# A change to a kernel

A Trainium2 kernel in raw Bass. Each change is traced through the code before it is run; then its result is given, and at the end why.

## The inputs

From the reference program:

~~~python
D_MODEL = 1024
BATCH = 1
SEQ = 256
DEPTH = 1
HEAD_DIM = 64
DILATED_GROUPS = ((128, 1), (512, 4), (2048, 16))
N_DIL = len(DILATED_GROUPS)
HEADS_PER_GROUP = 8
N_ATTN_HEADS = N_DIL * HEADS_PER_GROUP
ATTN_WIDTH = N_ATTN_HEADS * HEAD_DIM
ATTN_OUT_WIDTH = HEADS_PER_GROUP * HEAD_DIM
ATTN_BLOCK = 128
N_REL_BUCKETS = 32
REL_MAX_DISTANCE = 2048
D_INNER = 2 * D_MODEL
SSM_HEAD_DIM = 64
N_SSM_HEADS = D_INNER // SSM_HEAD_DIM
N_SSM_GROUPS = 4
HEADS_PER_SSM_GROUP = N_SSM_HEADS // N_SSM_GROUPS
D_STATE = 128
CONV_WIDTH = 4
SSD_CHUNK = 128
XBC_WIDTH = D_INNER + 2 * N_SSM_GROUPS * D_STATE
N_BRANCHES = 2
D_FF = -(-8 * D_MODEL // (3 * 256)) * 256
IN_PROJ_WIDTH = 3 * ATTN_WIDTH + D_INNER + XBC_WIDTH + N_SSM_HEADS + N_BRANCHES * D_MODEL
EPS = 1e-6
DEPTH_2 = 4
GRID_W = 64
CTX_LEN = 256
N_MIXERS = 3
D_FF_2 = 4 * D_MODEL
GLA_HEADS = 4
GLA_KEY_DIM = D_MODEL // 2
GLA_VAL_DIM = D_MODEL
GLA_DK = GLA_KEY_DIM // GLA_HEADS
GLA_DV = GLA_VAL_DIM // GLA_HEADS
def setup_inputs(seed=0):
    out = dict(first_inputs(seed))
    for name, value in second_inputs(seed + 1).items():
        if name != "x":
            out[name + "_2"] = value
    return out
def setup_inputs(seed=0):
    import zlib
    import numpy as np
    out = dict(_drawn_inputs(seed))
    spreads = {}
    factors = {'norm1_w': 2.782,
     'conv_b': 3.427,
     'ssm_norm_w': 4.72,
     'norm2_w': 3.795,
     'g_norm_mix_2': 5.091,
     'g_norm_mlp_2': 3.401,
     'gla_b_g_2': 4.261,
     'gla_g_head_2': 8.0,
     'conv_b_pw1_2': 43.289,
     'conv_b_dw_2': 37.326,
     'conv_ln_g_2': 43.538,
     'conv_ln_b_2': 178.795,
     'conv_b_pw2_2': 64.0,
     'attn_g_q_2': 28.379,
     'attn_g_k_2': 25.991,
     'd_skip': 2.9}
    for name, (base, spread) in spreads.items():
        noise = np.random.default_rng([zlib.crc32(name.encode()), seed]).standard_normal(out[name].shape)
        drawn = base * np.exp(spread * noise) if base else spread * noise
        out[name] = __import__('jax').numpy.asarray(drawn.astype(out[name].dtype))
    for name, factor in factors.items():
        out[name] = (out[name] * factor).astype(out[name].dtype)
    return out
~~~

## The kernel

This version passes the check below. Parts that the changes do not touch are left out, as marked.

~~~python
from contextlib import ExitStack
import numpy as np
import concourse.bass as bass
from concourse import mybir
F32 = mybir.dt.float32
F32R = mybir.dt.float32r
ALU = mybir.AluOpType
ACT = mybir.ActivationFunctionType
AX = mybir.AxisListType
P = 128
D = 1024
KC = D // P
S = 256
T2 = 2 * S
# ... lines 15 to 18 left out
SPL = 2
MODU = 24
GAPM = 6
# ... lines 22 to 37 left out
LAYERS = 4
FF2 = 4 * D
GH = 4
# ... lines 41 to 47 left out
def layout(items):
    at, n = {}, 0
    for name, w in items:
        at[name] = (n, w)
# ... lines 52 to 109 left out
        self.eng, self.sems, self.n = eng, sems, {}
    def value(self, key):
        return self.n.get(key, 0)
    def next(self, name, k=1, key=None):
        key = key or "w " + name
        self.n[key] = self.n.get(key, 0) + k
        return self.sems[name], self.value(key)
    def made(self, name, k=1):
        self.n["m " + name] = self.n.get("m " + name, 0) + k
        return self.sems[name], k
# ... lines 120 to 139 left out
def unit_plan():
    u = []
    def run(what, n):
        u.extend((what, k) for k in range(n))
# ... lines 144 to 173 left out
            run((("mlp_out", i), p), 4)
# ... lines 175 to 186 stand in the diff
        return [(what[0][1] + 2, m) for m in range(GAPM)]
    if k == 3 and what in (("gla_out", 0), "pw2", "att_out"):
        return [((("gla_out", 0), "pw2", "att_out").index(what) + 1, m) for m in range(GAPM, 2 * GAPM)]
    return []
def mod_beside(what, k):
    if what in ("q", "k", "v"):
        return 0, ("q", "k", "v").index(what) * 6 + k
    if what == "xbc" and k < 6:
        return 0, 18 + k
    if isinstance(what, tuple) and isinstance(what[0], tuple) and what[0][1] < LAYERS - 1 and what[1] < 2:
        (kind, layer), p = what
        n = 8 * p + (4 if kind == "mlp_out" else 0) + k
        if n < MODU - 2 * GAPM:
            return layer + 1, 2 * GAPM + n
    return None
# ... lines 202 to 207 left out
def places(ring):
    split = [p for p, (what, k) in enumerate(ring) if not is_mod(what)]
    plain = [p for p, (what, k) in enumerate(ring) if is_mod(what)]
    at = {}
    for n, p in enumerate(split):
        what, k = ring[p]
# ... lines 214 to 218 left out
def place(nc, ctx):
    b = Buffers()
    def sb(stack, name, shape, dt=F32):
        return stack.enter_context(nc.sbuf_tensor(name, shape, dt))
# ... lines 223 to 225 left out
    b.whi = [sb(ctx, f"whi{i}", [P, KC, UC], F32R) for i in range(SPL)]
    b.wlo = [sb(ctx, f"wlo{i}", [P, KC, UC], F32R) for i in range(SPL)]
    b.x = sb(ctx, "x", [P, KC, T2])
    b.part = [sb(ctx, f"part{i}", [P, T2]) for i in range(4)]
    b.rstd = sb(ctx, "rstd", [P, T2])
    b.cond = sb(ctx, "cond", [P, KC, 32])
    b.modrow = sb(ctx, "modrow", [P, UC])
    b.mod = [sb(ctx, f"mod{i}", [P, 2 * MODC]) for i in range(2)]
# ... lines 234 to 237 left out
        b.xn1 = [sb(one, f"xn1{n}", [P, KC, S], F32R) for n in ("hi", "lo")]
# ... lines 239 to 268 left out
    b.xn = [sb(ctx, f"xn{n}", [P, KC, T2], F32R) for n in ("hi", "lo")]
# ... lines 270 to 296 left out
    b.bank = [ctx.enter_context(nc.psum_tensor(f"bank{i}", [P, 512], F32)) for i in range(8)]
# ... lines 298 to 321 left out
def turned_keys(b, h, d):
    return b.gqk[:, GH + h, :].rearrange("p (a t) -> p a t", t=P) if d else b.kdt0[h % 2][:]
def asked(i):
    return S if i == LAYERS - 1 else T2
def decay_buffers(b, h, d):
    if (h, d) == (0, 1):
        return [b.silu[:, KC - 1 - n, :] for n in range(5)]
# ... lines 329 to 334 stand in the diff
def loads(nc, b, dram, R, sp):
# ... lines 336 to 340 left out
    wall, ring = dram["wall"], dram["ring"]
    split, plain, at = places(ring)
    for pos in range(len(ring)):
        if pos >= RAW:
# ... lines 345 to 347 left out
            else:
                sp.wait_ge(R.sems["lo_ready"], split.index(before) + 1)
# ... lines 350 to 364 left out
def products(nc, b, R, pe, ring):
    mm = nc.tensor.matmul
    g = {"chunks": 0, "unit": 0, "norms": 0, "mods": 0}
    split, plain, at = places(ring)
    bank = b.bank
    cst = lambda name: b.cst[:, CST[name][0]:CST[name][0] + CST[name][1]]
    ident, ones, tri = cst("ident"), cst("ones"), cst("tri")
    def three(out, w, x, first, last):
        (wh, wl), (xh, xl) = w, x
        mm(out, wh, xh, start=first, stop=False)
        mm(out, wh, xl, start=False, stop=False)
        return mm(out, wl, xh, start=False, stop=last)
    def unit(x, t, kc=KC, k0=0, tokens_out=False, fresh=False, single=False,
             between=None):
        s = g["unit"] % SPL
        pe.wait_ge(*R.next("lo_ready"))
        for c in range(1 if single else 2):
            both = 2 if single else 1
            if g["chunks"] >= 4:
                pe.wait_ge(*R.next("chunk_taken", both))
            out = bank[2 * s + c]
            if not tokens_out:
                for k in range(kc):
                    if fresh and c == 0:
                        pe.wait_ge(*R.next("part_lo"))
                    last = three(out[:, 0:t], [w[s][:, k, c * P:(c + 1) * P] for w in (b.whi, b.wlo)],
                                 [h[:, k0 + k, 0:t] for h in x], k == 0, k == kc - 1)
            else:
                tiles = t // P // 2
                for a in range(tiles):
                    o = (c * tiles + a) * P
                    for k in range(kc):
                        last = three(out[:, a * UC:(a + 1) * UC], [h[:, k0 + k, o:o + P] for h in x],
                                     [w[s][:, k, :] for w in (b.whi, b.wlo)], k == 0, k == kc - 1)
            last.then_inc(*R.made("chunk_ready", both))
            g["chunks"] += both
# ... lines 401 to 406 stand in the diff
        for c in range(2):
            R.next("chunk_taken")
            pe.wait_ge(R.sems["chunk_taken"], g["chunks"] - 1)
            for k in range(KC):
                last = three(bank[2 + c][:, 0:t], [w[s][:, k, c * P:(c + 1) * P] for w in (b.whi, b.wlo)],
                             [h[:, k, 0:t] for h in x], k == 0, k == KC - 1)
                if k == KC - 1:
                    last.then_inc(*R.made("chunk_ready"))
# ... lines 415 to 418 left out
    def mods(layer, n, bank_of_sums, first):
        for _ in range(n):
            m = g["mods"]
            pos = plain[m]
            assert ring[pos] == (("mod", layer), m - MODU * layer)
            w = b.raw[pos % RAW]
            if m == 0:
                pe.wait_ge(R.sems["cond_ready"], 1)
            if m > MODU * layer + first:
                mod_sums(m - 1, layer, bank_of_sums, 0)
            pe.wait_ge(R.sems[f"raw_loaded{pos % RAW}"], 16 * (pos // RAW + 1))
            for kk in range(KC):
                strip = 32 * (kk % 4)
                last = mm(bank_of_sums[strip:strip + 32, 0:UC], b.cond[:, kk, :], w[:, kk, :],
                          start=(kk < 4), stop=(kk >= 4))
            last.then_inc(*R.made("mod_rows"))
            g["mods"] += 1
    def mod_sums(m, layer, bank_of_sums, first):
        pe.wait_ge(R.sems["mod_rows_taken"], m + 1)
        for c in range(2):
# ... lines 439 to 448 stand in the diff
            if mod:
# ... lines 450 to 461 stand in the diff
    for c in range(KC):
# ... lines 463 to 466 left out
    stage(6, b.xn1, S, fresh=True)
# ... lines 468 to 471 left out
        last = mm(bank[(4, 6, 7)[gr]][0:GROUP_HEADS, 0:384], b.relb[:, gr * GROUP_HEADS:(gr + 1) * GROUP_HEADS],
                  b.rel[:, 0:384], start=True, stop=True)
    last.then_inc(*R.made("rel_rows"))
    stage(6, b.xn1, S)
    stage(6, b.xn1, S, tokens_out=True)
    pe.wait_ge(R.sems["chunk_taken"], 2 * at["z"])
    pe.wait_ge(R.sems["mod_taken"], 1)
    def beside(before):
        for k in range(8):
            s = g["unit"] % SPL
            pe.wait_ge(*R.next("lo_ready"))
            for c in range(2):
                if k:
                    pe.wait_ge(R.sems["fill_taken"], before + 2 * k + c - 1)
                for r in range(KC):
                    last = three(bank[2 + c][:, 0:S], [w[s][:, r, c * P:(c + 1) * P] for w in (b.whi, b.wlo)],
                                 [h[:, r, 0:S] for h in b.xn1], r == 0, r == KC - 1)
                    if r == KC - 1:
                        last.then_inc(*R.made("chunk_ready"))
# ... lines 491 to 496 left out
        for _ in range(n):
# ... lines 498 to 513 left out
    def values(n):
        j, qt = PAIRS[n]
        pe.wait_ge(R.sems["turned_taken"], sum(len(turned_groups(q)) for _, q in PAIRS[:n + 1]))
# ... lines 517 to 526 left out
    def turn(n):
        j, qt = PAIRS[n]
        for group in turned_groups(qt):
            m = R.value("m turned_ready")
            if m >= 2:
                pe.wait_ge(R.sems["turned_taken"], m - 1)
            for i, (odd, gr, kt) in enumerate(group):
                pe.wait_ge(R.sems["diag_ready"], 2 * n + odd + 1)
                last = mm(bank[m % 2][:, i * P:(i + 1) * P], b.logits[n % 2][:, odd, gr, kt * P:(kt + 1) * P],
                          diagonal_of(b, n, odd), start=True, stop=True)
            last.then_inc(*R.made("turned_ready"))
# ... lines 538 to 553 left out
    stage(4, b.ao, S, kc=4, fresh=True)
    stage(12, b.xn1, S)
    stage(1, b.xn1, S, tokens_out=True)
    pe.wait_ge(R.sems["chunk_taken"], 2 * at["gates"])
# ... lines 558 to 606 left out
        last = mm(bank[6][:, ct * 64 + 32:ct * 64 + 64], ones, b.dt[:, 2, ct, :], start=True, stop=True)
    last.then_inc(*R.made("sums_ready"))
    for gr in range(SSM_G):
        last = nc.tensor.transpose(bank[7][:, gr * P:(gr + 1) * P], b.bc[:, gr, 0:P], ident)
# ... lines 611 to 640 left out
    stage(1, b.big, S, fresh=True)
    group_sum(3)
    stage(3, b.big, S)
# ... lines 644 to 651 stand in the diff
        last_layer = i == LAYERS - 1
        gate_bank, turn_bank, o_bank = bank[4], bank[5], bank[6:8]
# ... lines 654 to 674 left out
        def turn(h, c, tiles, out):
            for tt in tiles:
                last = nc.tensor.transpose(out[:, tt * P:(tt + 1) * P], b.go[:, tt, c * P:(c + 1) * P], ident)
            last.then_inc(*R.made("ot_ready"))
        def first_gates(k):
            if k < 2:
                gate_input(0, k)
# ... lines 682 to 691 stand in the diff
            pass
        pe.wait_ge(R.sems["chunk_taken"], 2 * at[("gla_r", i // 3)])
        CHUNK = ((4, 5, 6, 7, 0, 1, 2, 3), (7, 6, 5, 4, 3, 2, 1, 0))
        for h in range(GH):
            ahead = h + 1 < GH
            beside = slow_unit(b.xn, t) if ahead else iter(())
# ... lines 698 to 701 left out
            for s in range(8):
# ... lines 703 to 708 left out
                if with_o:
                    if s == 0 and h:
                        pe.wait_ge(*R.next("o_taken"))
# ... lines 712 to 726 left out
                if h and s in (1, 2):
                    if s == 1:
                        pe.wait_ge(*R.next("o_taken"))
                    else:
                        pe.wait_ge(*R.next("ot_taken"))
                    turn(h - 1, s - 1, range(t // P), turn_bank)
                if ahead and s in (3, 7):
                    if h and s == 3:
                        pe.wait_ge(*R.next("ot_taken"))
                    weights(h + 1, s // 4)
                if not ahead and not last_layer and s in (5, 6):
                    if s == 5:
                        pe.wait_ge(*R.next("o_taken"))
                        pe.wait_ge(*R.next("ot_taken"))
                    turn(h, s - 5, range(2, 4), (turn_bank, gate_bank)[s - 5])
                next(beside, None)
                if ahead and s == 3:
# ... lines 744 to 756 stand in the diff
            pe.wait_ge(*R.next("tapw_ready"))
# ... lines 758 to 771 left out
        def join_before(k):
            if k >= 2:
                join(k - 2)
# ... lines 775 to 781 stand in the diff
        pe.wait_ge(*R.next("mean_summed", KC - 2))
# ... lines 783 to 787 left out
        for c in range(KC):
# ... lines 789 to 795 stand in the diff
                pe.wait_ge(*R.next("head_squares"))
# ... lines 797 to 809 left out
        def heads_before(u):
# ... lines 811 to 824 left out
        def turn(n):
            tiles = 4 if PAIR_STEPS[n][1] < 2 else 2
            for odd in range(2):
                pe.wait_ge(*R.next("diag_ready"))
                if n:
                    pe.wait_ge(*R.next("turned_taken"))
                for i in range(tiles):
                    last = mm(bank[TURNED_BANKS[odd]][:, i * P:(i + 1) * P],
                              b.prob[n % 2][odd][:, i * P:(i + 1) * P], b.diag[n % 2][odd][:], start=True, stop=True)
                last.then_inc(*R.made("turned_ready"))
        def values(n):
# ... lines 836 to 838 left out
            if n % 4 == 0 and j >= 2:
                pe.wait_ge(R.sems["part_lo"], parts_before + j - 1)
            for i, kt in enumerate(tiles):
                for odd in range(2):
                    base = HD * odd
                    last = mm(bank[VALUE_BANKS[j % 2]][base:base + HD, qt * P:(qt + 1) * P],
# ... lines 845 to 851 stand in the diff
        scores(0)
# ... lines 853 to 860 left out
        for n in range(len(PAIR_STEPS)):
            if n + 2 < len(PAIR_STEPS):
                scores(n + 2)
            turn(n)
            if n:
                values(n - 1)
        R.next("turned_taken", 2)
# ... lines 868 to 893 stand in the diff
    g = {"unit": 0, "taken": 0, "part": 0}
    blocks, plain, at = places(ring)
    bank = b.bank
    def tables():
        nc.scalar.preload_act_table_set("natural_log_exp_and_others")
    def split():
        u = g["unit"]
        pos = blocks[u]
        act.wait_ge(R.sems[f"raw_loaded{pos % RAW}"], 16 * (pos // RAW + 1))
        if u >= SPL:
            act.wait_ge(*R.next("chunk_ready", 2, "hl_free"))
        nc.scalar.copy(b.whi[u % SPL][:], b.raw[pos % RAW][:]).then_inc(*R.made("hi_ready"))
        g["unit"] += 1
    def part(dst, src=None, width=None, by_chunk=None):
# ... lines 908 to 910 left out
            act.wait_ge(R.sems["chunk_taken"], by_chunk)
        src = b.part[g["part"] % 4][:, 0:width] if src is None else src
        nc.scalar.copy(dst, src).then_inc(*R.made("part_hi"))
        g["part"] += 1
    def chunk():
# ... lines 916 to 924 stand in the diff
            else:
                body(k)
            g["taken"] += 1
    def bank_of(c):
        return bank[2 * (g["taken"] % SPL) + c]
# ... lines 930 to 933 left out
    def squares(src, t, n=KC):
        act.wait_ge(*R.next("norm_input"))
        act.wait_ge(R.sems["part_lo"], R.value("m part_hi"))
        for c in range(n):
            square(c, src(c), t)
    def taken_squares(t):
        def body(k):
            for c in range(2):
                R.n["evac"] += 1
# ... lines 943 to 951 stand in the diff
        fn(b.rstd[:, 0:t], bank[4][:, 0:t], ACT.Ln, bias=b.small[:, 63:64], scale=1.0 / width) \
            .then_inc(*R.made("stat_read"))
        act.wait_ge(*R.own("stat_read"))
# ... lines 955 to 960 stand in the diff
    act.wait_ge(R.sems["x_loaded"], 16)
# ... lines 962 to 974 left out
    def z_column(c):
        chunk()
        nc.scalar.copy(b.z[:, 2 * (g["taken"] - at["z"]) + c, :], bank[2 + c][:, 0:S]).then_inc(*R.made("fill_taken"))
# ... lines 978 to 1091 left out
    def branches(k):
        R.n["evac"] += 2
        for c in range(2):
            if k < 4:
                gate = gates_of(b, 2 * k + c)
                fn(gate, gate, ACT.Sigmoid).then_inc(*R.made("gate_ready"))
            else:
# ... lines 1099 to 1117 stand in the diff
            p = b.part[g["part"] % 4]
            for s in range(t // S):
                o, sc, sh = s * S, 2 * (which * KC + c) + s, 2 * (3 * which * KC + c) + s
                fn(p[:, o:o + S], p[:, o:o + S], ACT.Identity, scale=b.modg[i % 2][:, sc:sc + 1],
                   bias=b.mod[i % 2][:, sh:sh + 1]).then_inc(*R.made("act_step"))
            act.wait_ge(*R.own("act_step"))
            nc.scalar.copy(b.xn[0][:, c, 0:t], p[:, 0:t]).then_inc(*R.made("part_hi"))
            g["part"] += 1
    def wide_gates(t):
        def body(k):
# ... lines 1128 to 1132 left out
    def gla(i, t):
        last_layer = i == LAYERS - 1
# ... lines 1135 to 1142 left out
        def decays(h, d):
# ... lines 1144 to 1146 left out
            fn(enb[:, 0:asked(i)], cum[:, 0:asked(i)], ACT.Exp, scale=-1.0 / 16).then_inc(*R.made("expb_ready"))
# ... lines 1148 to 1153 left out
        def output_norm(h, half):
            act.wait_ge(*R.next("o_ready"))
            at = 4 * h + 2 * half
            for tt in range(2):
                fn(b.modrow[:], bank[6 + half][:, tt * DV:(tt + 1) * DV], ACT.Square,
                   accum_out=b.small[:, at + tt:at + tt + 1]).then_inc(*R.made("act_step"))
# ... lines 1160 to 1168 left out
        def gated_parts(c, n, waits):
            for fc in range(c, c + n):
                act.wait_ge(*R.next("ot_taken", waits if fc == c else 1))
                nc.scalar.copy(b.xn[0][:, fc, 0:t], b.silu[:, fc, 0:t]).then_inc(*R.made("part_hi"))
# ... lines 1173 to 1179 left out
        def beside_v(k):
# ... lines 1181 to 1187 stand in the diff
        output_gate(0, 0)
        output_gate(0, 1)
        g["taken"] += 1
        for h in range(GH):
            ahead = h + 1 < GH
            tables()
            if h:
                output_norm(h - 1, 0)
            if ahead:
                log_gate(h + 1, 0)
# ... lines 1198 to 1203 stand in the diff
            if ahead:
# ... lines 1205 to 1209 left out
                split()
                g["taken"] += 1
            else:
# ... lines 1213 to 1219 stand in the diff
                base(k - 2)
# ... lines 1221 to 1231 left out
        def base(k):
# ... lines 1233 to 1241 stand in the diff
        act.wait_ge(R.sems["part_lo"], R.value("m part_hi"))
# ... lines 1243 to 1249 left out
        for c in range(KC):
            act.wait_ge(*R.next("ln_ready"))
            if c >= 4:
                act.wait_ge(R.sems["part_lo"], R.value("m part_hi") + (-3))
            src = b.part[g["part"] % 4]
            fn(src[:], b.dw[:, c, :], ACT.Silu, bias=b.vec[:, VEC["ln_b"][0] + c:VEC["ln_b"][0] + c + 1]) \
                .then_inc(*R.made("act_step"))
# ... lines 1257 to 1263 stand in the diff
                act.wait_ge(*R.next("heads_summed"))
# ... lines 1265 to 1270 left out
        def head_squares(u):
            if u:
                head_rstd(u - 1)
            for n, c in enumerate(HEADS_OF_BLOCK[u]):
                R.n["evac"] += 1
                act.wait_ge(R.sems["chunk_taken"], R.value("evac"))
                fn(b.part[n][:], b.aqk[:, c, :], ACT.Square).then_inc(*R.made("head_squares"))
# ... lines 1278 to 1287 left out
        def diagonal(n):
            act.wait_ge(*R.next("recip_ready"))
            o = CST["ident"][0]
            for odd in range(2):
# ... lines 1292 to 1298 stand in the diff
        for n in range(len(PAIR_STEPS)):
            exponent(n)
            diagonal(n)
            if n >= 5 and n % 4 == 1:
                part(b.xn[0][:, n // 4 - 1, :], width=T2)
        part(b.xn[0][:, KC - 1, :], width=T2)
        R.next("qn_ready", 2)
        stage(4, taken_squares(T2))
    for i in range(LAYERS):
# ... lines 1308 to 1322 left out
        def hidden(k):
# ... lines 1324 to 1327 left out
            for c in range(2):
# ... lines 1329 to 1335 stand in the diff
    g = {"part": 0}
    split, plain, at = places(ring)
    def part(hi, lo, src=None, width=None):
        pool.wait_ge(*R.next("part_hi"))
        src = b.part[g["part"] % 4][:, 0:width] if src is None else src
        tt(lo, src, hi, ALU.subtract).then_inc(*R.made("part_lo"))
# ... lines 1342 to 1380 left out
    for i in range(LAYERS):
# ... lines 1382 to 1384 left out
        if i % 3 == 0:
            pool.wait_ge(R.sems["chunk_taken"], 2 * at[("gla_g1", i // 3)])
# ... lines 1387 to 1404 left out
        else:
            pool.wait_ge(R.sems["chunk_taken"], 2 * at["att_k"] + 2)
# ... lines 1407 to 1412 left out
def vectors(nc, b, R, dve, ring):
# ... lines 1414 to 1416 left out
    blocks, plain, at = places(ring)
    bank = b.bank
# ... lines 1419 to 1432 left out
    def split():
        u = g["unit"]
        dve.wait_ge(*R.next("hi_ready"))
        ttn(b.wlo[u % SPL][:], b.raw[blocks[u] % RAW][:], b.whi[u % SPL][:], ALU.subtract).then_inc(*R.made("lo_ready"))
        g["unit"] += 1
    def part(width):
        if g["part"] >= 4:
            dve.wait_ge(*R.next("part_lo"))
        g["part"] += 1
        return b.part[(g["part"] - 1) % 4][:, 0:width]
    def in_place():
        R.n["w part_lo"] += 1
        g["part"] += 1
    def chunk():
# ... lines 1447 to 1455 stand in the diff
            g["taken"] += 1
            beside = mod_beside(what, number)
            if beside:
                take_rows(bank[5])
                if mod_last(*beside):
                    m = mod_first(*beside)
                    take_mods(beside[0], m, beside[1] + 1 - m, bank[5])
    def take_rows(bank_of_rows):
        m = g["rows"]
        dve.wait_ge(R.sems["mod_rows"], m + 1)
        if m:
            dve.wait_ge(R.sems["mod_ready"], m)
        cp(b.modrow[:], bank_of_rows[:, 0:UC]).then_inc(*R.made("mod_rows_taken"))
        g["rows"] += 1
    def take_mods(layer, k, n, sums):
        dve.wait_ge(R.sems["mod_ready"], MODU * layer + k + n)
        m = b.mod[layer % 2][:].rearrange("p (m s) -> p m s", s=2)
        ttn(m[:, 2 * k:2 * (k + n), :], sums[:, UC + 4 * k:UC + 4 * (k + n)].rearrange("p (m s) -> p m s", s=2),
            vec("b_mod", layer * MODC + 2 * k, 2 * n).unsqueeze(2).to_broadcast([P, 2 * n, 2]), ALU.add) \
            .then_inc(*R.made("mod_taken"))
        if k + n == MODU:
            dve.wait_ge(*R.own("mod_taken"))
            for which, name in enumerate(("g_mix", "g_mlp")):
                sc = m[:, (1 + 3 * which) * KC:(2 + 3 * which) * KC, :]
                stt(b.modg[layer % 2][:].rearrange("p (n c s) -> p n c s", n=2, s=2)[:, which, :, :], sc, 1.0,
                    vec(name, layer * KC, KC).unsqueeze(2).to_broadcast([P, KC, 2]), ALU.add, ALU.mult) \
                    .then_inc(*R.made("dve_step"))
            dve.wait_ge(*R.own("dve_step"))
    def take_to(buf, t, off=0, reverse=False, scale=None):
        def body(k):
# ... lines 1486 to 1520 left out
    stage(6, take_to(b.qk, S, reverse=True))
    dve.wait_ge(*R.next("rel_rows"))
    for gr in range(NG):
        last = ttn(b.reltab[:, gr, :], bank[(4, 6, 7)[gr]][0:GROUP_HEADS, 0:384],
                   b.rel[0:GROUP_HEADS, 384 * (gr + 1):384 * (gr + 2)], ALU.add)
    last.then_inc(*R.made("rel_table"))
    stage(6, take_to(b.qk, S, off=12))
# ... lines 1528 to 1594 left out
                    dve.wait_ge(R.sems["chunk_taken"], R.value("m chunk_taken") + (c - 1))
# ... lines 1596 to 1625 left out
        last = stt(b.dt[:, 2, ct, :], b.dt[:, 3, ct, :], -1.0, b.dt[:, 7, 0, :], ALU.mult, ALU.mult)
# ... lines 1627 to 1642 left out
        last = cp(b.dt[:, 4 + s, :, :], bank[6][:, 0:128].rearrange("p (c s h) -> p s c h", c=2, s=2)[:, s, :, :])
# ... lines 1644 to 1665 left out
        last = ttn(b.gap[n % 2][:], b.gap[n % 2][:], b.cbm[:, gr:gr + 1, :].to_broadcast([P, 4, P]), ALU.mult)
# ... lines 1667 to 1687 left out
    def group_halves(gr):
        dve.wait_ge(R.sems["part_hi"], hi_before + 4 * gr + 4)
        cols = slice(4 * gr, 4 * gr + 4)
        ttn(b.big[1][:, cols, :], b.xs[:, cols, :], b.big[0][:, cols, :], ALU.subtract).then_inc(*R.made("part_lo", 4))
        for _ in range(4):
# ... lines 1693 to 1739 left out
    def add_to_x(k):
        for c in range(2):
            chunk()
# ... lines 1743 to 1750 stand in the diff
            ttn(b.sg[1][:, 0:S], bank_of(0)[:, 0:S], b.sg[0][:, 0:S], ALU.mult).then_inc(*R.made("chunk_taken"))
            dve.wait_ge(*R.own("chunk_taken"))
# ... lines 1753 to 1759 stand in the diff
    def streams(t):
        return [(s, s * S) for s in range(t // S)]
    def mcol(i, v, c, s):
        o = 2 * (v * KC + c) + s
        return b.mod[i % 2][:, o:o + 1]
    def norm_mod(i, which, t):
# ... lines 1766 to 1773 stand in the diff
            ttn(b.xn[1][:, c, 0:t], b.part[(first + c) % 4][:, 0:t], b.xn[0][:, c, 0:t], ALU.subtract) \
# ... lines 1775 to 1788 stand in the diff
                chunk()
                for s, o in streams(t):
                    ch = 2 * k + c
                    last = stt(b.x[:, ch, o:o + S], bank_of(c)[:, o:o + S], mcol(i, v, ch, s),
                               b.x[:, ch, o:o + S], ALU.mult, ALU.add)
                last.then_inc(*R.made("chunk_taken"))
        return body
    def gla(i, t):
        last_layer = i == LAYERS - 1
        gi = i // 3
        def g1take(k):
            dve.wait_ge(*R.next("chunk_ready", 2))
            cp(b.g1[:], bank_of(0)[0:48, :]).then_inc(*R.made("chunk_taken", 2))
        def log_gate(h, d):
            z, ab, eb, enb, cum = decay_buffers(b, h, d)
            dve.wait_ge(*R.next("zg_ready"))
            sct(z, bank[4][:], vec("gla_b", (gi * 2 + d) * GH + h), None, ALU.add).then_inc(*R.made("z_ready"))
# ... lines 1806 to 1845 left out
        def scale_output(h, half):
# ... lines 1847 to 1851 left out
            last.then_inc(*R.made("o_taken"))
        def gate_output(h, c, o, n, turn_bank):
# ... lines 1854 to 1856 left out
            ttn(r, turn_bank[:, o:o + n], r, ALU.mult).then_inc(*R.made("ot_taken"))
# ... lines 1858 to 1875 left out
        def vtake(k):
# ... lines 1877 to 1880 left out
            if k == 0:
                dve.wait_ge(*R.own("chunk_taken"))
                decay(0, 0)
# ... lines 1884 to 1890 stand in the diff
        take_gate(0, 0)
        g["taken"] += 1
        for h in range(GH):
            ahead = h + 1 < GH
            for s in range(8):
# ... lines 1896 to 1927 left out
                elif s == 6:
                    if ahead:
                        decay(h + 1, 1)
                    elif not last_layer:
                        gate_output(h, 1, S, S, bank[4])
                elif ahead:
                    take_gate(h + 1, 0)
# ... lines 1935 to 1944 stand in the diff
                nc.vector.memset(b.u[:, c, :, o:o + PADT], 0.0).then_inc(*R.made("dve_step"))
        dve.wait_ge(*R.own("dve_step"))
        def glu(k):
# ... lines 1948 to 1964 left out
        def own_taps(k):
            acc = b.dw[:, k, :].rearrange("p (s t) -> p s t", s=2)
            for tap in range(4 * TAP_GROUPS[k], TAPS):
                w, u = vec("dw_w", k * TAPS + tap), b.u[:, k, :, tap:tap + S]
                step(sct(acc, u, w, vec("dw_b", k), ALU.mult, ALU.add) if tap == 4 * TAP_GROUPS[k] else
# ... lines 1970 to 1982 stand in the diff
            ttn(b.xn[1][:, c, :], b.part[(first + c) % 4][:], b.xn[0][:, c, :], ALU.subtract).then_inc(*R.made("part_lo"))
            in_place()
        first = g["part"]
        for c in range(KC):
            stt(b.dw[:, c, :], b.dw[:, c, :], vec("ln_g", c), b.rstd[:], ALU.mult, ALU.mult).then_inc(*R.made("ln_ready"))
# ... lines 1988 to 1990 left out
        def take(k):
            for c in range(2):
# ... lines 1993 to 1995 left out
                for s, o in streams(T2):
# ... lines 1997 to 2003 stand in the diff
            for n, c in enumerate(HEADS_OF_BLOCK[u]):
# ... lines 2005 to 2014 left out
        def take_heads(u):
# ... lines 2016 to 2051 left out
                   bank[TURNED_BANKS[odd]][:, 0:nt * P].rearrange("p (a t) -> p a t", t=P)) \
                    .then_inc(*R.made("turned_taken"))
# ... lines 2054 to 2060 stand in the diff
        take_rotated(5)
        scale_heads(6)
# ... lines 2063 to 2076 left out
    for i in range(LAYERS):
# ... lines 2078 to 2086 left out
        def hidden(k):
            for c in range(2):
                chunk()
                dve.wait_ge(*R.next("gate_ready"))
# ... lines 2091 to 2097 stand in the diff
    ring = unit_plan()
    reltab = nc.dram_tensor("relative_offsets", [GROUP_HEADS, NG, 384], F32, kind="Internal").ap()
    dram = {"x": x, "vec": vec, "cst": cst, "rel": rel, "relb": relb, "wall": wall, "wg2": wg2, "rope": rope,
            "out": out, "reltab": reltab, "ring": ring}
    with ExitStack() as ctx:
        b = place(nc, ctx)
        sems = {n: ctx.enter_context(nc.semaphore(n)) for n in SEMS}
        block = ctx.enter_context(nc.Block())
        @block.sync
        def _(sp):
            loads(nc, b, dram, Role(nc.sync, sems), sp)
        @block.tensor
        def _(pe):
            products(nc, b, Role(nc.tensor, sems), pe, ring)
        @block.scalar
        def _(act):
            splits_and_functions(nc, b, Role(nc.scalar, sems), act, ring)
        @block.gpsimd
        def _(pool):
            halves_and_mixes(nc, b, Role(nc.gpsimd, sems), pool, ring, dram)
        @block.vector
        def _(dve):
            vectors(nc, b, Role(nc.vector, sems), dve, ring)
def lay_out(a):
# ... lines 2122 to 2141 left out
    def unit(w):
        r, c = w.shape
        u = np.zeros((P, KC, UC), np.float32)
        u[:, :r // P, :c] = w.reshape(r // P, P, c).transpose(1, 0, 2)
        return u.reshape(P, UW)
# ... lines 2147 to 2218 left out
    for n, (what, k) in enumerate(plan):
# ... lines 2220 to 2224 left out
    tokens = np.concatenate([a["x"][0], a["ctx_2"][0]])
# ... lines 2226 to 2240 left out
~~~

## The check

Each version is built for the chip and then run in the instruction-level simulator with its race detector on. The run must end, and the outputs must be finite and agree with the reference within bounds. A version can fail by a data race, a semaphore race, a deadlock, NaN or inf, wrong values, a read of memory that it has not written, or a refusal by the build. The simulator fills memory that was never written with NaN and refuses most reads of bytes that still belong to an earlier tile.

## Change 1, to the kernel above

~~~diff
--- before.py
+++ after.py
@@ -175,12 +175,13 @@
     ring = []
     for n, block in enumerate(u):
         ring.append(block)
-        if n:
-            ring.extend((("mod", layer), m) for layer, m in mods_after(*u[n - 1]))
+        if n > 1:
+            ring.extend((("mod", layer), m) for layer, m in mods_of_gap(*u[n - 2]))
+        if n and mod_beside(*u[n - 1]):
+            layer, m = mod_beside(*u[n - 1])
+            ring.append((("mod", layer), m))
     return ring
-def mods_after(what, k):
-    if mod_beside(what, k):
-        return [mod_beside(what, k)]
+def mods_of_gap(what, k):
     if k == 3 and what == ("ffn_out", 2):
         return [(1, m) for m in range(GAPM)]
     if k == 3 and isinstance(what, tuple) and what[1] == 3 and what[0][0] == "mlp_out" and what[0][1] < LAYERS - 2:
@@ -329,6 +330,7 @@
     return [a[:] for a in b.part] + [b.rstd[:]]
 def join_bank(k):
     return 4 if k < KC - 2 else k - (KC - 2)
+OUT_ROWS = (1, 3)
 HEADS_OF_BLOCK = ((8, 9), (10, 11), (), (0, 1), (2, 3), (4, 5), (6, 7))
 PAIR_STEPS = [(j, qt) for j in range(QH // 2) for qt in (0, 2, 1, 3)]
 SCORE_BANKS, TURNED_BANKS, VALUE_BANKS = ((0, 1), (6, 7)), (4, 5), (2, 3)
@@ -401,6 +403,30 @@
             if between and c == 0:
                 between()
         g["unit"] += 1
+    def first_units(x, tokens, kc=KC, tail=3, single=False):
+        columns = [(n, c) for n in range(2) for c in range(1 if single and not n else 2)]
+        made = lambda n: 2 if single and not n else 1
+        first = g["unit"]
+        w = lambda n, k, c: [h[(first + n) % SPL][:, k, c * P:(c + 1) * P] for h in (b.whi, b.wlo)]
+        out = lambda n, c: bank[2 * ((first + n) % SPL) + c][:, 0:tokens[n]]
+        for n, c in columns:
+            pe.wait_ge(*R.next("chunk_taken", made(n)))
+        for k in range(kc - tail):
+            pe.wait_ge(*R.next("part_lo"))
+            for n, c in columns:
+                if k == 0 and c == 0:
+                    pe.wait_ge(*R.next("lo_ready"))
+                three(out(n, c), w(n, k, c), [h[:, k, 0:tokens[n]] for h in x], k == 0, False)
+            yield k
+        for m, (n, c) in enumerate(columns):
+            for k in range(kc - tail, kc):
+                if m == 0:
+                    pe.wait_ge(*R.next("part_lo"))
+                last = three(out(n, c), w(n, k, c), [h[:, k, 0:tokens[n]] for h in x], False, k == kc - 1)
+            last.then_inc(*R.made("chunk_ready", made(n)))
+            g["chunks"] += made(n)
+            yield kc - tail + m
+        g["unit"] += 2
     def slow_unit(x, t):
         s = g["unit"] % SPL
         pe.wait_ge(*R.next("lo_ready"))
@@ -439,10 +465,11 @@
             o = UC + 4 * (m - MODU * layer - first) + 2 * c
             last = mm(bank_of_sums[:, o:o + 2], b.modrow[:, c * P:(c + 1) * P], cst("strips"), start=True, stop=True)
         last.then_inc(*R.made("mod_ready"))
-    def stage(n, x, t, fresh=False, beside=None, between=None, **kw):
+    def stage(n, x, t, fresh=False, beside=None, between=None, ahead=0, **kw):
         for k in range(n):
-            what, number = ring[split[g["unit"]]]
-            unit(x, t, fresh=fresh and k == 0, between=between and (lambda: between(k)), **kw)
+            what, number = ring[split[g["unit"] - max(ahead - k, 0)]]
+            if k >= ahead:
+                unit(x, t, fresh=fresh and k == 0, between=between and (lambda: between(k)), **kw)
             if beside:
                 beside(k)
             mod = mod_beside(what, number)
@@ -450,12 +477,14 @@
                 mods(mod[0], 1, bank[5], mod_first(*mod))
                 if mod_last(*mod):
                     mod_sums(MODU * mod[0] + mod[1], mod[0], bank[5], 0)
-    def norm_sum(t, n=KC):
+    def norm_sum(t, n=KC, within=None):
         if g["norms"]:
             pe.wait_ge(*R.next("stat_read"))
         g["norms"] += 1
         pe.wait_ge(*R.next("square_summed", n - 2))
         mm(bank[4][:, 0:t], ones, b.part[2][:, 0:t], start=True, stop=False)
+        if within:
+            within()
         pe.wait_ge(*R.next("square_ready", n))
         mm(bank[4][:, 0:t], ones, b.part[(n - 1) % 2][:, 0:t], start=False, stop=True).then_inc(*R.made("sum_ready"))
     pe.wait_ge(R.sems["first_loaded"], 32)
@@ -644,8 +673,10 @@
     stage(4, b.big, S, k0=KC, fresh=True)
     stage(4, b.big, S, fresh=True)
     norm_sum(S)
+    for _ in first_units(b.xn1, (S, S)):
+        pass
     for p, n in enumerate((8, 8, 6)):
-        stage(n, b.xn1, S, fresh=(p == 0))
+        stage(n if p else n - 2, b.xn1, S)
         stage(4, b.big, S, kc=n, fresh=True)
     norm_sum(S)
     def gla(i, t):
@@ -682,10 +713,10 @@
         def first_weights(k):
             if 1 <= k < 3:
                 weights(0, k - 1)
+        behind_norm(i, 0, T2, (T2, asked(i)), single=True)
         pe.wait_ge(R.sems["wg2_loaded"], 16 * (i // 3 + 1))
-        stage(1, b.xn, T2, fresh=True, single=True)
         pe.wait_ge(R.sems["chunk_taken"], 2 * at[("gla_qk", i // 3)])
-        stage(2, b.xn, asked(i), beside=first_gates)
+        stage(2, b.xn, asked(i), beside=first_gates, ahead=1)
         stage(2, b.xn, T2)
         stage(4, b.xn, T2, tokens_out=True, beside=first_weights)
         for _ in slow_unit(b.xn, t):
@@ -744,13 +775,15 @@
                     gate_input(h + 1, 1)
             for _ in beside:
                 pass
-        pe.wait_ge(*R.next("o_taken"))
-        pe.wait_ge(*R.next("ot_taken", 1 if last_layer else 2))
-        for c in range(2):
-            turn(GH - 1, c, range(2), (turn_bank, gate_bank)[c])
+        pe.wait_ge(R.sems["chunk_taken"], 2 * at[("gla_out", i // 3)])
+        for k in first_units(b.xn, (t, t), tail=2):
+            if k == OUT_ROWS[last_layer]:
+                pe.wait_ge(*R.next("o_taken"))
+                pe.wait_ge(*R.next("ot_taken", 1 if last_layer else 2))
+                for c in range(2):
+                    turn(GH - 1, c, range(2), (turn_bank, gate_bank)[c])
         pe.wait_ge(*R.next("ot_taken", 2))
-        pe.wait_ge(R.sems["chunk_taken"], 2 * at[("gla_out", i // 3)])
-        stage(4, b.xn, t, fresh=True)
+        stage(2, b.xn, t)
     def conv():
         def depthwise(k):
             pe.wait_ge(R.sems["chunk_taken"], 2 * (at["pw1"] + k + 1))
@@ -775,7 +808,8 @@
         def depthwise_before(k):
             if k:
                 depthwise(k - 1)
-        stage(8, b.xn, T2, fresh=True, between=join_before, beside=depthwise_before)
+        behind_norm(1, 0, T2, (T2, T2))
+        stage(8, b.xn, T2, between=join_before, beside=depthwise_before, ahead=2)
         join(6)
         depthwise(7)
         join(7)
@@ -789,7 +823,9 @@
             pe.wait_ge(*R.next("square_ready"))
             mm(bank[4][:, :], ones, b.part[c % 4][:], start=(c == 0), stop=(c == KC - 1)) \
                 .then_inc(*R.made("first_summed" if c < KC - 1 else "sum_ready"))
-        stage(4, b.xn, T2, fresh=True)
+        for _ in first_units(b.xn, (T2, T2)):
+            pass
+        stage(2, b.xn, T2)
     def attention():
         def head_sums(u):
             for n, c in enumerate(HEADS_OF_BLOCK[u]):
@@ -845,7 +881,8 @@
                               b.av[:, kt, (j // 2) * HD:(j // 2 + 1) * HD], b.pt[n % 2][odd][:, i, :],
                               start=(i == 0), stop=(i == len(tiles) - 1))
             last.then_inc(*R.made("values_ready"))
-        stage(2, b.xn, T2, fresh=True, beside=heads_before)
+        behind_norm(2, 0, T2, (T2, T2))
+        stage(2, b.xn, T2, beside=heads_before, ahead=2)
         stage(1, b.xn, T2, tokens_out=True, beside=lambda k: heads_before(2))
         stage(4, b.xn, T2, beside=lambda k: heads_before(3 + k))
         pe.wait_ge(R.sems["chunk_taken"], 2 * at["att_out"])
@@ -868,26 +905,32 @@
         R.next("exp_ready", 4)
         values(len(PAIR_STEPS) - 1)
         stage(4, b.xn, T2, fresh=True)
-    def gap_sum(i, t, m):
+    def behind_norm(i, which, t, tokens, **kw):
         if i == LAYERS - 1:
             norm_sum(t)
+            for _ in first_units(b.xn, tokens, **kw):
+                pass
             return
-        mods(i + 1, 2, bank[5], m)
-        norm_sum(t)
-        mods(i + 1, GAPM - 2, bank[5], m)
-        mod_sums(MODU * (i + 1) + m + GAPM - 1, i + 1, bank[5], 0)
+        m = which * GAPM
+        block = lambda n=1: mods(i + 1, n, bank[5], m)
+        norm_sum(t, within=block)
+        block(2)
+        for k in first_units(b.xn, tokens, **kw):
+            if k in (1, 3, 4):
+                block()
+            if k == 5:
+                mod_sums(MODU * (i + 1) + m + GAPM - 1, i + 1, bank[5], 0)
     for i in range(LAYERS):
         t = S if i == LAYERS - 1 else T2
-        gap_sum(i, T2, 0)
         if i % 3 == 0:
             gla(i, t)
         elif i % 3 == 1:
             conv()
         else:
             attention()
-        gap_sum(i, t, GAPM)
+        behind_norm(i, 1, t, (t, t))
         for p in range(4):
-            stage(4, b.xn, t, fresh=(p == 0))
+            stage(4, b.xn, t, ahead=0 if p else 2)
             stage(4, b.hid, t, fresh=True)
 def splits_and_functions(nc, b, R, act, ring):
     fn = nc.scalar.activation
@@ -916,9 +959,9 @@
         act.wait_ge(*R.next("chunk_ready", 1, "evac"))
     def room():
         act.wait_ge(R.sems["chunk_taken"], R.value("evac") + (-2))
-    def stage(n, body=None, last=False):
+    def stage(n, body=None, last=False, ahead=False):
         for k in range(n):
-            if not (last and k == n - 1):
+            if not (last and k == n - 1) and not (ahead and k == 0):
                 split()
             if body is None:
                 R.n["evac"] = R.n.get("evac", 0) + 2
@@ -943,9 +986,10 @@
                 act.wait_ge(R.sems["chunk_taken"], R.value("evac"))
                 square(2 * k + c, b.x[:, 2 * k + c, 0:t], t)
         return body
-    def rstd(t, width):
+    def rstd(t, width, ahead=True):
         R.next("square_summed")
-        tables()
+        if ahead:
+            split()
         rstd_of(t, width)
     def rstd_of(t, width):
         act.wait_ge(*R.next("sum_ready"))
@@ -955,6 +999,7 @@
         fn(b.rstd[:, 0:t], b.rstd[:, 0:t], ACT.Exp, scale=-0.5).then_inc(*R.made("rstd_ready"))
     def norm(t):
         squares(lambda c: b.x[:, c, 0:t], t)
+        tables()
         rstd(t, D)
     tables()
     act.wait_ge(R.sems["dve_step"], 1)
@@ -1099,19 +1144,21 @@
                 part(b.big[0][:, 2 * (k - 4) + c, :], width=S)
     stage(8, branches)
     stage(4, taken_squares(S))
+    tables()
     rstd(S, D)
     for c in range(KC):
         part(b.xn1[0][:, c, :], width=S)
-    for n in (8, 8, 6):
+    for p, n in enumerate((8, 8, 6)):
         def ffn(k):
             chunk()
             room()
             fn(b.sg[0][:, 0:S], bank_of(0)[:, 0:S], ACT.Sigmoid).then_inc(*R.made("gate_ready"))
             R.n["evac"] += 1
             part(b.big[0][:, k, :], width=S, by_chunk=R.value("evac"))
-        stage(n, ffn)
+        stage(n, ffn, ahead=(p == 0))
         stage(4, taken_squares(S) if n == 6 else None)
-    rstd(S, D)
+    tables()
+    rstd(S, D, ahead=False)
     def operand_parts(i, which, t):
         for c in range(KC):
             act.wait_ge(*R.next("part_ready"))
@@ -1181,7 +1228,7 @@
             R.n["evac"] += 2
             if 1 <= k < 3:
                 turned(0, k - 1)
-        stage(1)
+        stage(1, ahead=True)
         stage(4, beside_qk)
         stage(4, beside_v)
         split()
@@ -1198,6 +1245,7 @@
                 decays(h + 1, 0)
                 turned(h + 1, 0)
             else:
+                split()
                 gated_parts(0, 4, 1)
             if not last_layer:
                 output_norm(h, 1)
@@ -1213,7 +1261,7 @@
                 gated_parts(4, 2, 1)
         output_norm(GH - 1, 0)
         gated_parts(6, 2, 1 if last_layer else 3)
-        stage(4, taken_squares(t))
+        stage(4, taken_squares(t), ahead=True)
     def conv():
         def glu(k):
             if k >= 2:
@@ -1233,9 +1281,10 @@
             act.wait_ge(*R.next("strips_joined"))
             fn(b.dw[:, k, :], bank[4][:], ACT.Identity, bias=b.vec[:, VEC["dw_b"][0] + k:VEC["dw_b"][0] + k + 1]) \
                 .then_inc(*R.made("dw_based"))
-        stage(8, glu)
+        stage(8, glu, ahead=True)
         strips(7)
         R.next("strips_joined", 2)
+        split()
         tables()
         act.wait_ge(*R.next("mean_ready"))
         fn(b.nmean[:], bank[5][:], ACT.Copy, scale=1.0 / D).then_inc(*R.made("mean_taken"))
@@ -1257,7 +1306,8 @@
             act.wait_ge(*R.own("act_step"))
             nc.scalar.copy(b.xn[0][:, c, :], src[:]).then_inc(*R.made("part_hi"))
             g["part"] += 1
-        stage(4, taken_squares(T2))
+        stage(4, taken_squares(T2), ahead=True)
+        tables()
     def attention():
         def head_rstd(u):
             for n, c in enumerate(HEADS_OF_BLOCK[u]):
@@ -1292,7 +1342,7 @@
                 col = 28 + 2 * (n % 2) + odd
                 fn(b.diag[n % 2][odd][:], b.cst[:, o:o + P], ACT.Copy, scale=b.small[:, col:col + 1]) \
                     .then_inc(*R.made("diag_ready"))
-        stage(2, head_squares)
+        stage(2, head_squares, ahead=True)
         stage(1, lambda k: head_squares(2))
         stage(4, lambda k: head_squares(3 + k))
         head_rstd(6)
@@ -1329,7 +1379,7 @@
                 n = R.value("evac") + (c - 1)
                 part(b.hid[0][:, 2 * k + c, 0:t], width=t, by_chunk=n)
         for p in range(4):
-            stage(4, hidden)
+            stage(4, hidden, ahead=(p == 0))
             stage(4, taken_squares(T2) if p == 3 and i < LAYERS - 1 else None, last=(p == 3 and i == LAYERS - 1))
 def halves_and_mixes(nc, b, R, pool, ring, dram):
     tt = nc.gpsimd.tensor_tensor
@@ -1447,9 +1497,9 @@
         dve.wait_ge(*R.next("chunk_ready"))
     def bank_of(c):
         return bank[2 * (g["taken"] % SPL) + c]
-    def stage(n, body, last=False):
+    def stage(n, body, last=False, ahead=False):
         for k in range(n):
-            if not (last and k == n - 1):
+            if not (last and k == n - 1) and not (ahead and k == 0):
                 split()
             what, number = ring[blocks[g["taken"]]]
             body(k)
@@ -1743,8 +1793,9 @@
             o = b.x[:, 2 * k + c, 0:S]
             ttn(o, bank_of(c)[:, 0:S], o, ALU.add).then_inc(*R.made("chunk_taken"))
     stage(4, add_to_x)
+    split()
     norm1("norm2")
-    for n in (8, 8, 6):
+    for fp, n in enumerate((8, 8, 6)):
         def ffn(k):
             chunk()
             dve.wait_ge(*R.next("gate_ready"))
@@ -1753,7 +1804,7 @@
             p = part(S)
             chunk()
             ttn(p, bank_of(1)[:, 0:S], b.sg[1][:, 0:S], ALU.mult).then_inc(*R.made("chunk_taken"))
-        stage(n, ffn)
+        stage(n, ffn, ahead=(fp == 0))
         stage(4, add_to_x)
     norm1("final", b.x)
     settle()
@@ -1766,8 +1817,9 @@
         if i == 0 and which == 0:
             x_ready()
         ahead = i < LAYERS - 1
-        for _ in range(2 if ahead else 0):
+        if ahead:
             take_rows(bank[5])
+        split()
         dve.wait_ge(*R.next("rstd_ready"))
         def second_half(c):
             dve.wait_ge(R.sems["part_hi"], first + c + 1)
@@ -1775,14 +1827,16 @@
                 .then_inc(*R.made("part_lo"))
         first = g["part"]
         for c in range(KC):
-            if ahead and 1 <= c <= GAPM - 2:
+            if ahead and c in (1, 2, 5):
                 take_rows(bank[5])
-            if ahead and c == GAPM - 1:
-                take_mods(i + 1, which * GAPM, GAPM, bank[5])
             ttn(part(t), b.x[:, c, 0:t], b.rstd[:, 0:t], ALU.mult).then_inc(*R.made("part_ready"))
             if c:
                 second_half(c - 1)
         second_half(KC - 1)
+        if ahead:
+            take_rows(bank[5])
+            take_rows(bank[5])
+            take_mods(i + 1, which * GAPM, GAPM, bank[5])
     def add_gated(i, v, t):
         def body(k):
             for c in range(2):
@@ -1884,7 +1938,7 @@
                 decay(0, 1)
             elif k < 3:
                 take_weights(0, k - 1)
-        stage(1, g1take)
+        stage(1, g1take, ahead=True)
         stage(4, qk)
         stage(4, vtake)
         split()
@@ -1935,10 +1989,12 @@
                     take_weights(h + 1, 1)
                     split()
                     g["taken"] += 1
+                else:
+                    split()
         scale_output(GH - 1, 0)
         for c in range(2):
             gate_output(GH - 1, c, 0, S, bank[5 - c])
-        stage(4, add_gated(i, 2, t))
+        stage(4, add_gated(i, 2, t), ahead=True)
     def conv(i):
         for c in range(KC):
             for o in (0, PADT + S):
@@ -1970,13 +2026,14 @@
                      stt(acc, u, w, acc, ALU.mult, ALU.add))
             dve.wait_ge(R.sems["strips_joined"], k + 1)
             ttn(b.dw[:, k, :], bank[join_bank(k)][:], b.dw[:, k, :], ALU.add).then_inc(*R.made("dw_ready"))
-        stage(8, glu)
+        stage(8, glu, ahead=True)
         own_taps(6)
         own_taps(7)
         dve.wait_ge(*R.next("mean_taken"))
         for c in range(KC):
             ttn(b.dw[:, c, :], b.dw[:, c, :], b.nmean[:], ALU.subtract).then_inc(*R.made("centred"))
         dve.wait_ge(*R.own("centred"))
+        split()
         dve.wait_ge(*R.next("rstd_ready"))
         def second_half(c):
             dve.wait_ge(R.sems["part_hi"], first + c + 1)
@@ -1997,7 +2054,7 @@
                     last = stt(b.x[:, ch, o:o + S], b.sg[c][:, o:o + S], mcol(i, 2, ch, s),
                                b.x[:, ch, o:o + S], ALU.mult, ALU.add)
                 last.then_inc(*R.made("chunk_taken"))
-        stage(4, take)
+        stage(4, take, ahead=True)
     def attention(i):
         cos, sin = b.rope[:, P:P + S], b.rope[:, P + S:P + 2 * S]
         def scale_heads(u):
@@ -2054,7 +2111,7 @@
         def pair(j):
             dve.wait_ge(*R.next("values_ready", 4))
             cp(part(T2), bank[VALUE_BANKS[j % 2]][:]).then_inc(*R.made("part_ready"))
-        stage(2, take_heads)
+        stage(2, take_heads, ahead=True)
         stage(1, lambda k: take_heads(2))
         stage(4, lambda k: take_heads(3 + k))
         maxima(0)
@@ -2091,7 +2148,7 @@
                 stt(part(t), bank_of(c)[:, 0:t], 0.0, b.sg[c][:, 0:t], ALU.max, ALU.mult) \
                     .then_inc(*R.made("chunk_taken"))
         for p in range(4):
-            stage(4, hidden)
+            stage(4, hidden, ahead=(p == 0))
             stage(4, add_gated(i, 5, t), last=(p == 3 and i == LAYERS - 1))
     cp(b.small[:, 60:61], b.small[:, 63:64]).then_inc(*R.made("result_ready"))
 def program(nc, x, vec, cst, rel, relb, wall, wg2, rope, out):
~~~

### Trace

1. Hunks in order.
- `unit_plan`: the six gap mods move behind block n of `u[n - 2]`; beside mods stay behind `u[n - 1]`.
- `OUT_ROWS = (1, 3)` is new.
- `first_units`: two units in parallel, banks `2*s+c` (all of 0 to 3); semaphores `chunk_taken`, `part_lo`, `lo_ready`, `chunk_ready`.
- PE `stage(ahead)`, `norm_sum(within)`.
- FFN, gla, gla_out, conv, pw2 and attention call `first_units` or `behind_norm`; `gap_sum` is replaced.
- ACT and DVE: an extra `split()` before each such pair, and `ahead` skips the split of trip k = 0. `tables()` moves. `rstd(..., ahead=False)` serves the final norm.
- DVE `norm_mod`: 1 + 3 + 2 `take_rows`, with `take_mods` last.

2. Ring order against PE order. For gla_out, with u[n-2] = its k=3, block n is the second mlp_in block. The ring reads mlp_in0, mlp_in1, mods 6..11, the beside mod of mlp_in0 (12), mlp_in2, the beside mod of mlp_in1 (13). PE: `behind_norm` issues mods 6..11. Then `stage(4, ..., ahead=2)` at k=0 takes `ring[split[unit - 2]]`, which is mlp_in0, and issues 12; k=1 issues 13; k=2 runs the third unit and issues 14. The assertion `ring[pos] == (("mod", layer), ...)` holds. For gla, `ahead=1` makes k=0 name gla_qk0; gla_g1 has a string in `what[0]`, so it has no beside mod.

3. Number of mods. `within=block` gives 1, `block(2)` gives 2, and k in (1, 3, 4) gives 3: six, which is `GAPM`. `first_units` yields 0..4 and then 5..8 (5..7 with `single`), so k==5 always exists for the last `mod_sums`. DVE takes 1 before the split, then c = 1, 2, 5, then two: six.

4. Can PE and DVE lock over the rows? Row numbers are relative to the gap.
- Row 0: PE inside `norm_sum`, with no sums needed since m equals first. DVE takes it before `split()`.
- Row 1 needs `mod_rows_taken` 1: met. Row 2 needs row 1 taken, at c=1, after `rstd_ready`. That follows `sum_ready`, which PE issued before `block(2)`.
- DVE at c=2 takes row 2; its `mod_ready` 2 comes from the sums issued ahead of row 2.
- PE at k=0 and 1 needs `part_lo` 1 and 2. Halves 0 and 1 run at c=1 and c=2, the second after that take. Row 3 then needs row 2 taken: done.
- PE k=3 needs half 3, at c=4. DVE at c=5 takes row 3, issued after k=1: present. PE then issues row 4 after k=3.
- PE k=4 needs half 4, run in c=5. Row 5 needs row 4 taken, which is after half 7; halves 5 to 7 depend only on ACT's `part_hi`. So PE waits a while, then goes on. The last take needs `mod_ready` 5, issued ahead of row 5. `take_mods` needs 6, issued at k==5, which needs row 5 taken. The chain has no cycle.

5. Splits. ACT already runs one split ahead (the `last` argument skips the final one). The extra split puts both slots in place and the skipped k=0 restores the lead. Pairs: FFN (ACT inside `rstd`, DVE before `norm1("norm2")`), each `norm_mod` against gla g1, pw1, attention or mlp p=0, pw2, and gla_out. All balance on both engines. The extra ACT split waits `chunk_ready` for the unit two before, whose results were already consumed, so it cannot depend on the pair. DVE's split stands before `rstd_ready`, and ACT splits before `rstd_of`, so `lo_ready` does not depend on `rstd_ready`. Whether the first norm in the left-out ACT lines calls `norm` or `rstd_of` is unseen; `rstd_of` exists separately and conv's printed split suggests it is called directly there.

6. Is mod 0 loadable when `within` asks for it? It follows two split blocks in the ring. The second is split by ACT just before `rstd_of`, with no wait on `sum_ready` ahead of it. The loader waits on `lo_ready` of a position RAW back; with at least two slots, mod 0 needs at most the already split first block. RAW itself is left out. No loop is visible.

7. `first_units` waits. Per column `chunk_taken` advances by `made(n)`, four in total, so from a lag of four it reaches all earlier chunks. DVE and ACT took those before the norm. `part_lo`: 5 + 3, or 6 + 2 with tail=2, is eight as in a fresh unit. Increments on `chunk_ready` come in unit and column order (2,1,1 with `single`), which fits `g1take`'s wait for 2. MATMULs complete in program order, so cumulative waits are unambiguous.

8. PSUM groups. Four groups are open at once, but each is in its own bank; the Trainium skill says a `first_mm` clears only its own 2 KiB bank on the quadrants written. Bank 4 holds the norm and bank 5 the mods. Pair outputs of 512 fp32 columns fill exactly one bank.

9. gla_out. Now banks 0 to 3 may be written before `o_taken`. Do readers remain? `slow_unit` chunks in banks 2 and 3 are covered by `chunk_taken` at `2 * at[gla_out]`. Products of the head loop in banks 0 and 1 lie in left-out lines. An o product has to wait for its evacuated scores, but a final state read cannot be ruled out here. For a deadlock: before the turns PE needs `part_lo` 2 (or 4). ACT's `gated_parts(0, 4, 1)` stands before `output_norm(GH - 1, 0)`, and DVE's split is before `scale_output`. Rows 6 and 7, which need the turns, are only read in the tail, k = 6 and 7. Yield 1 or 3 precedes them, so the turns come in time. The remaining `ot_taken` 2 keeps banks 4 and 5 safe for `behind_norm`.

10. Conv and attention. `join_before` does nothing for k<2, and `depthwise_before(1)` still runs after the second unit. `join` uses banks 0 and 1 for k=6, 7; `dw_ready` and the squares of all rows precede pw2's pair. Attention's `heads_before(0)` and `(1)` follow the pair. gla's `wg2_loaded` wait still precedes the gate products.

11. Writers and readers of `b.modrow`: `take_rows` writes, `mod_sums` reads. ACT's `output_norm` dump comes only after `o_ready`, far behind the k==5 sums. `take_mods` targets `mod[(i+1) % 2]`, while the current layer reads `mod[i % 2]`. Weight slots are guarded by `hl_free`, then `hi_ready`, then `lo_ready`.

12. Forecast: no fault follows from the printed lines. The riskiest new access is the early write of banks 0 and 1 at gla_out, closed in part by `pe.wait_ge(R.sems["chunk_taken"], 2 * at[("gla_out", i // 3)])` and the `part_lo` and `lo_ready` waits, with the rest in unseen lines. If it fails, a race there is likeliest. A pass is expected.

Verdict before the run: it passes the check (chance of passing: 71 in 100).

### Result

The version failed with a data race.

~~~text
PsumBankConflict: PSUM bank conflict (core 0): PE WRITE(bank5) and the earlier DVE READ(bank5) both use PSUM bank 5, partitions 0-31, and nothing orders them: the earlier instruction is DVE instruction #883 and engine PE is only synchronized with DVE instructions through #882.
Prior Instruction I-25613 : DVE TensorTensor wait:S[mod_ready]>=36 out=[dt.float32@mod1_set+24:[[96, 128], [1, 24]]] in=[dt.float32@bank5_set+280:[[512, 128], [1, 24]], dt.float32@vec_set+236:[[1338, 128], [1, 12], [0, 2]]] op=AluOpType.add  update:S[mod_taken]++1
Current Instruction I-8328 :  PE Matmult wait:S[raw_loaded0]>=624 out=[dt.float32@bank5_set:[[512, 32], [1, 256]]] in=[dt.float32@raw0_set:[[2048, 128], [1, 256]], dt.float32@cond_set:[[256, 128], [1, 32]]] start_tensor_calc=True stop_tensor_calc=False tile_size=(128, 32) tile_position=(0, 0) 
~~~

## Trying a fix

The current line is the first PE matmul of a mod row into `bank[5]`. The prior line is DVE's `take_mods`: `mod_ready` 36 is 24 + 6 + 6, so it takes mods 6 to 11 of layer 1. The next mod, 12, likely opens a new `mod_first` group, so `mods` skips `mod_sums` and its wait. Before, `take_mods` preceded halves 5 to 7, and the fresh unit before mod 12 waited for their `part_lo`. Change 1 puts `take_mods` after `second_half(KC - 1)`, while `if k >= ahead:` drops that unit. PE lacks an order behind the read itself. Since `take_mods` needs the k == 5 sums, which follow all eight halves, it cannot simply return there. A wait for `mod_taken` at the end of `behind_norm` also covers the later bank 5 users of gla, conv and attention. PE must count sets taken in `stage` too.

~~~diff
--- before.py
+++ after.py
@@ -478,4 +478,5 @@
                 if mod_last(*mod):
                     mod_sums(MODU * mod[0] + mod[1], mod[0], bank[5], 0)
+                    R.next("mod_taken", key="mod_sets")
     def norm_sum(t, n=KC, within=None):
         if g["norms"]:
@@ -921,4 +922,5 @@
             if k == 5:
                 mod_sums(MODU * (i + 1) + m + GAPM - 1, i + 1, bank[5], 0)
+        pe.wait_ge(*R.next("mod_taken", key="mod_sets"))
     for i in range(LAYERS):
         t = S if i == LAYERS - 1 else T2
~~~

Each `take_mods` raises `mod_taken` once, and PE counts one per `mod_last` and one per gap, so the wait covers the reading instruction. DVE reaches it with the k == 5 sums, the rows already issued and ACT's `part_hi`, none of which needs later PE work, so no deadlock follows. The risk is an unprinted `take_mods` call or a row group outside `stage`, which would spoil the count. A hidden race at gla_out in banks 0 and 1 also remains possible. Chance of passing: 76 in 100.

The patched version passed the check.

The run confirms the cure: PE now waits for the increment of the read itself, and the count from `stage` held. The patched version was not run on a chip. It keeps the early columns and gives up only overlap of `take_mods` with the PE work behind `behind_norm`, also where bank 5 is not used next. The cause is short by one half: at `c == GAPM - 1` the take also stood before `second_half(4)`. That mod 12 opens a group rests on left-out lines. The printed lines show no other place to mend.

## Why change 1 failed

The rule is the Trainium skill's page on PSUM: a PE write and a Vector access may not share a bank and 32-partition quadrant unordered, even at disjoint columns. Here the write takes the columns below `UC` and the read those above. The eight `part_lo` waits of the fresh unit protected them before. On a chip an overlap raises `PSUM_COLLISION` and may give wrong data; intervening matmuls may often hide it (not run), but nothing guarantees that.

The trace in hindsight. Step 2 reached the exact spot, "k=0 takes `ring[split[unit - 2]]`, which is mlp_in0, and issues 12", but tested only the ring assertion. Step 4 followed `take_mods` to its `mod_ready` 6 and asked only about deadlock. Step 8 closed on "bank 5 the mods", as if one user of the bank meant no conflict. Step 11 looked at the `mod[(i+1) % 2]` that `take_mods` writes, never at the bank 5 columns it reads.

It was assumed that whatever follows the sixth row's `mod_sums` comes after DVE's read. In the printed `mods`, the wait in `mod_sums` is skipped when `if m > MODU * layer + first` is false, and `mod_rows_taken` precedes `take_mods` in any case. The removed `c == GAPM - 1` line should have prompted a list of the waits that went with it.

Step 12's "no fault follows from the printed lines" was false; it ranked the early write of banks 0 and 1 as riskiest. The patched version keeps that write unchanged, and its run reported nothing there.

To carry over. When a PSUM read is moved behind the last result that the matmul engine waits for, look for that engine's next write to the same bank and quadrant, at any columns, and for a wait ahead of it on the increment of that read or of an instruction ordered after the read.
